# A change to a kernel

A Trainium2 kernel in raw Bass. Each change is traced through the code before it is run; then its result is given, and at the end why.

## The inputs

From the reference program:

~~~python
D_MODEL = 1024
BATCH = 1
SEQ = 1024
DEPTH = 1
ML_H = 4
ML_HD = D_MODEL // 8
ML_W = ML_H * ML_HD
ML_CONV = 4
ML_CHUNK = 64
ATT_H = 8
ATT_KV = 2
ATT_HD = 64
ATT_W = ATT_H * ATT_HD
WINDOW = 128
ATT_BLOCK = WINDOW
ROPE_THETA = 10000.0
MIX_W = ML_W + ATT_W
IN_COLS = 4 * ML_W + 2 * ML_H + ATT_W + 2 * ATT_KV * ATT_HD
D_FF = 2816
FFN_CONV = 3
N_MOD = 6
RMS_EPS = 1e-6
HEAD_DIM = 64
N_Q_HEADS = 8
N_KV_HEADS = 2
Q_PER_KV = N_Q_HEADS // N_KV_HEADS
ATTN_WIDTH = N_Q_HEADS * HEAD_DIM
KV_WIDTH = N_KV_HEADS * HEAD_DIM
ROPE_PAIRS = HEAD_DIM // 4
Q_BLOCK = 128
POOL_WINDOWS = (2, 4, 8, 16)
N_POOL_GROUPS = len(POOL_WINDOWS)
POOL_WIDTH = D_MODEL - ATTN_WIDTH
POOL_GROUP_DIM = POOL_WIDTH // N_POOL_GROUPS
MIX_WIDTH = ATTN_WIDTH + POOL_WIDTH
IN_WIDTH = ATTN_WIDTH + 2 * KV_WIDTH + POOL_WIDTH
D_FF_2 = ((8 * D_MODEL // 3 + 255) // 256) * 256
GRID_W = 64
EPS = 1e-6
_drawn_inputs = setup_inputs
def setup_inputs(seed=0):
    out = dict(first_inputs(seed))
    for name, value in second_inputs(seed + 1).items():
        if name != "x":
            out[name + "_2"] = value
    return out
def setup_inputs(seed=0):
    import zlib
    import numpy as np
    out = dict(_drawn_inputs(seed))
    spreads = {}
    factors = {'pre_mix_g': 3.751,
     'ml_conv_b': 8.0,
     'ml_i_b': 200.0,
     'ml_norm_g': 7.46,
     'attn_sinks': 8.0,
     'attn_norm_g': 4.042,
     'post_mix_g': 3.787,
     'pre_ffn_g': 2.773,
     'ffn_conv_b': 6.994,
     'post_ffn_g': 3.962,
     'norm1_g_2': 2.774,
     'q_norm_g_2': 8.0,
     'k_norm_g_2': 8.0,
     'pool_b_2': 6.442,
     'pool_scale_2': 3.127,
     'norm2_g_2': 7.709}
    for name, (base, spread) in spreads.items():
        noise = np.random.default_rng([zlib.crc32(name.encode()), seed]).standard_normal(out[name].shape)
        drawn = base * np.exp(spread * noise) if base else spread * noise
        out[name] = __import__('jax').numpy.asarray(drawn.astype(out[name].dtype))
    for name, factor in factors.items():
        out[name] = (out[name] * factor).astype(out[name].dtype)
    return out
~~~

## The kernel

This version passes the check below. Parts that the changes do not touch are left out, as marked.

~~~python
import math
from contextlib import ExitStack
import concourse.bass as bass
from concourse import mybir
F32 = mybir.dt.float32
F32R = mybir.dt.float32r
ALU = mybir.AluOpType
ACT = mybir.ActivationFunctionType
AX = mybir.AxisListType
P = 128
D = 1024
T = 1024
DK = D // P
NB = T // P
HALF = 512
FF = 2816
FT = FF // P
ML_H = 4
# ... lines 19 to 30 left out
N_FF = 3 * FT
# ... lines 32 to 49 left out
    def __init__(self, off, i=None, per=0):
        self.off, self.i, self.per = off, i, per
    def __add__(self, k):
        return At(self.off + k, self.i, self.per)
    def val(self, mul=1, add=0):
        return self.off * mul + add if self.i is None else self.i * (self.per * mul) + (self.off * mul + add)
# ... lines 56 to 68 left out
    def __init__(self, eng, sem, start):
        self.eng, self.sem, self.n, self.box = eng, sem, start[0], start
# ... lines 71 to 80 left out
def block_kernel(nc, a, out):
    ctx = ExitStack()
    with ctx:
        def sb(name, shape, dt=F32):
            return ctx.enter_context(nc.sbuf_tensor(name, shape, dt))
        sems, cleared = {}, []
        def sem(name):
            if name not in sems:
                sems[name] = cleared.pop() if cleared else ctx.enter_context(nc.semaphore(name))
            return sems[name]
# ... lines 91 to 94 left out
                def _(pool):
                    for n in old:
                        pool.sem_clear(sems[n])
# ... lines 98 to 101 left out
        identF = sb("identF", [P, P])
        onesF = sb("onesF", [P, P])
# ... lines 104 to 107 left out
        selF = sb("selF", [ML_H, ML_H, P])
        small = sb("small", [P, 64])
        identR = sb("identR", [P, P], F32R)
        bandR = sb("bandR", [P, 2, 2 * P], F32R)
        gateR = sb("gateR", [P, 2, DK, 64], F32R)
# ... lines 113 to 118 stand in the diff
        gateF = sb("gateF", [P, DK, 64])
        FREE_KB = 71
        ATT_KB = 6
        with nc.sbuf_tensor("arena_lead", [P, (FREE_KB - 32 - ATT_KB) * 256], F32), \
             nc.sbuf_tensor("query_operand", [P, ATT_KB * 256], F32R) as att_r, \
             nc.sbuf_tensor("hid_hi", [P, 4, T], F32R) as hidhi, \
             nc.sbuf_tensor("hid_lo", [P, 4, T], F32R) as hidlo:
            pass
        arena = sb("arena", [P, FREE_KB * 256])
        def ar(kb, *shape):
            n = 1
            for s in shape:
                n *= s
            v = arena[:, kb * 256:kb * 256 + n]
            if len(shape) == 2:
                return v.rearrange("p (a b) -> p a b", b=shape[1])
            return v
        ps = [ctx.enter_context(nc.psum_tensor(f"ps{i}", [P, T], F32)) for i in range(4)]
        up, down = ps[0:2], ps[2:4]
        x_park = nc.dram_tensor("x_park", (P, DK, T), F32, kind="Internal").ap()
        spill = nc.dram_tensor("spill", (P, 10, T), F32, kind="Internal").ap()
# ... lines 140 to 279 left out
                    def _(pool):
                        pool_prog(pool)
            n_up[0] += n
        def par_col(name, j=0, n=1):
            return par[:, PAR[name] + j:PAR[name] + j + n]
# ... lines 285 to 318 left out
        gbias, eps, sinks_in, csig = small[:, 18:19], small[:, 19:20], small[:, 24:32], small[:, 32:40]
# ... lines 320 to 324 left out
        squares, x_sums = ar(32, DK, T), up[0][:, :]
# ... lines 326 to 478 left out
        LN_EXP, EXP = "natural_log_exp_and_others", "exp_and_others"
# ... lines 480 to 493 left out
            def sp(self, sp):
                if self.park:
                    if self.y is not None:
                        sp.wait_ge(self.x_sum, DK)
                    sp.dma_start(x_park, self.src).then_inc(self.parked, 16)
            def act_rstd(self, act, r):
                nc.scalar.activation(self.rstd[r], self.sums[r], ACT.Ln, bias=eps, scale=1.0 / D).then_inc(self.log_done, 1)
                act.wait_ge(self.log_done, r + 1)
                nc.scalar.activation(self.rstd[r], self.rstd[r], ACT.Exp, scale=-0.5).then_inc(self.rstd_done, 1)
# ... lines 503 to 524 left out
            def pe(self, pe):
                if self.rounds == 2:
                    for k in range(DK):
                        pe.wait_ge(self.sq_done, k + 1)
                        sum_squares(self.sums[1], cbuf[:, k % 2, :], k == 0, k == DK - 1).then_inc(self.sum_done, 1)
# ... lines 530 to 568 left out
        qk, vt = ar(0, DK, T), ar(32, ML_H, T)
        hml = qk[:, 0:ML_H, :]
# ... lines 571 to 575 left out
        late_rows = (6 - ADA_FIRST) * DK
# ... lines 577 to 585 stand in the diff
        tables_in, raw_copied, rotated, rope_step = (sem("rope1_" + x) for x in ("tables", "copied", "rotated", "steps"))
        gate_sum, gate_row, rows_stored = sem("gate_sum"), sem("gate_rows"), sem("gate_rows_stored")
        g_dve, g_act, g_pe = sem("gates_vector"), sem("gates_scalar"), sem("gates_turned")
        gates_out = down[1]
# ... lines 590 to 592 left out
        def chunks(row):
            return row.rearrange("h (c t) -> h c t", t=P)
# ... lines 595 to 600 left out
        with nc.Block("w_in") as block:
# ... lines 602 to 616 left out
            def _(pe):
# ... lines 618 to 636 left out
                for t in range(2, N_IN):
                    pe.wait_ge(up_free, t + 1)
                    product(pe, up[t % 2], At(t))
# ... lines 640 to 651 stand in the diff
                        if seg:
                            pe.wait_ge(late_done, seg)
                        reduce_ada(down[1], seg * DK, late_acc[seg % 2]).then_inc(late_reduced, 1)
            @block.scalar
            def _(act):
# ... lines 657 to 659 left out
                for t in range(N_IN):
# ... lines 661 to 664 left out
                    if kind == "qkv":
                        if t >= 4:
                            act.wait_ge(spilled[t % 4], 16)
                        nc.scalar.activation(c, acc, ACT.Copy).then_inc(up_free, 1)
                        act.wait_ge(up_free, t + 3)
                        act.sem_inc(raw_copied, 1)
                    elif kind == "conv":
                        if t < 10:
                            act.wait_ge(spilled[t % 4], 32 if t >= 8 else 16)
                        nc.scalar.activation(c, acc, ACT.Identity, scale=conv_w(t - 6, 3),
                                             bias=par_col("ml_conv_b", t - 6)).then_inc(tap, 1)
                        act.wait_ge(up_free, t + 3)
# ... lines 677 to 683 stand in the diff
                        act.wait_ge(conv, 8)
                        nc.scalar.activation(c, acc, ACT.Sigmoid).then_inc(up_free, 1)
# ... lines 686 to 691 left out
                    if t == 2:
                        act.wait_ge(g_dve, 4)
# ... lines 694 to 702 left out
            def _(dve):
# ... lines 704 to 747 left out
                for t in range(N_IN):
# ... lines 749 to 758 left out
                    if kind_of(t) == "conv":
                        acc, c = up[t % 2], cbuf[:, t % 4, :]
                        dve.wait_ge(tap, t - 5)
                        for d in (1, 2, 3):
                            if d > 1:
                                dve.wait_ge(conv_step, 2 * (t - 6) + d - 1)
                            nc.vector.scalar_tensor_tensor(out=c[:, d:T], in0=acc[:, 0:T - d], scalar=conv_w(t - 6, 3 - d),
                                                           in1=c[:, d:T], op0=ALU.mult, op1=ALU.add)\
                              .then_inc(up_free if d == 3 else conv_step, 1)
# ... lines 768 to 775 stand in the diff
                        if k:
# ... lines 777 to 780 left out
                    for seg in late_closed(t - 2):
                        dve.wait_ge(late_reduced, seg + 1)
                        modulate(ADA_FIRST + seg, down[1][:, seg * DK:(seg + 1) * DK]).then_inc(late_done, 1)
# ... lines 784 to 788 left out
            def _(pool):
                for t, to in ((0, 8), (1, 9), (2, 4), (3, 5), (4, 6), (5, 7)):
                    if t == 1:
                        pool.wait_ge(raw_copied, 2)
# ... lines 793 to 841 stand in the diff
                    act.wait_ge(c_turned, c + 1)
                    if c >= 2:
# ... lines 844 to 871 stand in the diff
                    if c:
                        pe.wait_ge(c_tokens, c)
                        pe.wait_ge(c_weights, c)
                    for h in range(ML_H):
                        nc.tensor.transpose(ps_k[:, h, :], qk[:, 4 + h, tok(c)], identF[:, :])
                        nc.tensor.transpose(ps_v[:, h, :], vt[:, h, tok(c)], identF[:, :])
                        mm = nc.tensor.matmul(ps_s[:, h, :], qk[:, 4 + h, tok(c)], qk[:, h, tok(c)], start=True, stop=True)
# ... lines 879 to 968 stand in the diff
            t_sq, t_ss, t_log, t_rstd, t_nrm = (sem(name + x) for x in ("_sq", "_ss", "_log", "_rstd", "_normed"))
            t_kvq = sem(name + "_kvq")
            with nc.Block(name) as block:
                @block.sync
                def _(sp):
                    sp.dma_start(cos_t, a["rope"][:, 2 * table, :]).then_inc(t_in, 16)
                    sp.dma_start(sin_t, a["rope"][:, 2 * table + 1, :]).then_inc(t_in, 16)
                    if reload:
                        sp.dma_start(kvq, spill[:, 4:10, :]).then_inc(t_kvq, 16)
# ... lines 978 to 1028 left out
                def _(dve):
                    dve.wait_ge(t_in, 32)
                    for j in range(5):
                        if head_norm:
                            rstd = cbuf[:, 2 + j % 2, :]
                            dve.wait_ge(t_rstd, j + 1)
                            nc.vector.scalar_tensor_tensor(out=kvq[:, j, :], in0=kvq[:, j, :],
                                                           scalar=qg if j < 4 else kg, in1=rstd,
                                                           op0=ALU.mult, op1=ALU.mult).then_inc(t_nrm, 1)
# ... lines 1038 to 1040 left out
                        nc.vector.tensor_tensor(cbuf[:, j % 2, :], down[j % 2][:, :], sin_t, ALU.mult).then_inc(t_sin, 1)
                        nc.vector.tensor_tensor(kvq[:, j, :], kvq[:, j, :], cos_t, ALU.mult).then_inc(t_acc, 1)
                        dve.wait_ge(t_sin, j + 1)
                        dve.wait_ge(t_acc, 2 * j + 1)
                        nc.vector.tensor_tensor(kvq[:, j, :], kvq[:, j, :], cbuf[:, j % 2, :], ALU.add).then_inc(t_acc, 1)
# ... lines 1046 to 1086 stand in the diff
            ptile = ML_H * P
            vblocks = NB + pad // P
# ... lines 1089 to 1109 left out
            S = {x: sem(f"{name}_{x}") for x in (
                "keys", "vturned", "vhi", "vlo", "q_hi", "q_split", "scores", "stat", "neg_max", "exp", "sum", "recip",
                "scaled", "turned", "p_hi", "p_lo", "pv", "out_copy", "out", "band")}
# ... lines 1113 to 1119 stand in the diff
                                                 ACT.Copy).then_inc(S["keys"], 1)
                    for c in range(NB):
                        act.wait_ge(S["vturned"], c + 1)
                        nc.scalar.activation(vall[:, c + pad // P, :, 64:128],
                                             up[c % 2][:, 0:P].rearrange("p (g d) -> p g d", g=2),
                                             ACT.Copy).then_inc(S["vhi"], 1)
# ... lines 1126 to 1144 left out
                def _(pe):
                    for c in range(NB):
                        if c >= 2:
                            pe.wait_ge(S["vlo"], c - 1)
                        nc.tensor.transpose(up[c % 2][:, 0:P], va[:, c * P:(c + 1) * P],
                                            identF[:, :]).then_inc(S["vturned"], 1)
# ... lines 1151 to 1168 left out
            def tokens(n):
                return bass.ds(n.val(P), P)
# ... lines 1171 to 1189 left out
            def gr_closed(n, e):
                if not full:
                    return gr_before(n, e)
                return group_under(n, e) if closes(e) else None
# ... lines 1194 to 1203 stand in the diff
                        tok, q = tokens(n), qsts[n.off % 2]
                        ge(act, S["scores"], unit(n, 0), -per_n)
# ... lines 1206 to 1208 left out
                        nc.scalar.activation(qhi_odd[64:128, :, :], qa[64:128, :, tok], ACT.Copy).then_inc(S["q_hi"], 1)
                    def exponentials(n, e):
# ... lines 1211 to 1217 left out
                        else:
                            for r in range(4):
                                nc.scalar.activation(prob[sl][:, r * wk:(r + 1) * wk], up[sl][:, r * wk:(r + 1) * wk],
                                                     ACT.Exp, scale=SC, bias=st[:, sl, 4 + r:5 + r],
                                                     accum_out=st[:, sl, 8 + r:9 + r])
                            nc.scalar.activation(st[:, sl, 12:16], st[:, sl, 12:16], ACT.Exp).then_inc(S["exp"], 1)
# ... lines 1224 to 1226 left out
                    def body(n, more):
                        for e in range(per_n):
                            if e == 0 and more:
# ... lines 1230 to 1237 stand in the diff
                            for h in range(2):
                                act.wait_ge(S["turned"], u.val(2, h + 1))
                                nc.scalar.activation(half_of(pths[(e // units) % 2], e, h), half_src(h),
# ... lines 1241 to 1252 stand in the diff
                        nc.scalar.activation(otmp[0:64, :], ps_o[side(gr)][64:128, :], ACT.Copy).then_inc(S["out_copy"], 1)
                    query_blocks(act, ahead, body)
                @block.gpsimd
                def _(pool):
                    def band(n):
                        ge(pool, S["pv"], At(2 * n.off, n.i, 2 * n.per), -2)
# ... lines 1259 to 1266 stand in the diff
                        for e in range(per_n):
                            u, sl = unit(n, e), e % 2
                            pool.wait_ge(S["recip"], u.val(add=1))
                            q = 1 if full else 4
                            p = prob[sl].rearrange("p (r k) -> p r k", k=T // q)
                            nc.gpsimd.tensor_tensor(p, p, st[:, sl, 16:16 + q].unsqueeze(2).to_broadcast([P, q, T // q]),
# ... lines 1273 to 1282 stand in the diff
                    def scores(n, e, first=False):
# ... lines 1284 to 1288 left out
                        acc, q = up[e % 2], qsts[n.off % 2]
# ... lines 1290 to 1341 left out
                    def body(n, more):
                        for e in range(per_n):
# ... lines 1344 to 1346 left out
                            if group_under(n, e) is not None:
                                if full:
                                    part = e % units
                                    values(group_under(n, e), 1 - e // units, unit(n, e) + (-1),
# ... lines 1351 to 1360 stand in the diff
                @block.vector
                def _(dve):
# ... lines 1363 to 1404 left out
                    def outputs(n, gr, g):
                        dve.wait_ge(S["out_copy"], gr.val(add=1))
                        for half in range(2):
                            o_ = ps_o[side(gr)][0:64, :].rearrange("p (j s t) -> p j s t", s=2, t=P)[:, :, half, :]
                            t_ = otmp[0:64, :].rearrange("p (j s t) -> p j s t", s=2, t=P)[:, :, half, :]
                            ins = nc.vector.tensor_tensor(qa[64 * half:64 * half + 64, 2 * g:2 * g + 2, tokens(n)],
                                                          o_, t_, ALU.add)
                        ins.then_inc(S["out"], 1)
# ... lines 1413 to 1417 left out
                    def body(n, more):
                        for e in range(per_n):
# ... lines 1420 to 1427 left out
                            if gr is not None and full:
                                outputs(n if e >= units else n + (-1), gr, 1 - e // units)
                            elif gr is not None:
                                outputs(n if e else n + (-1), gr, ((e - 1) // units) % 2)
# ... lines 1432 to 1438 stand in the diff
        class Mix:
            def __init__(self):
                self.squared, self.summed, self.log_done, self.rstd_done = (
                    sem("mix_" + x) for x in ("squares", "sums", "logs", "rstd"))
                self.product = sem("mix_products")
                self.op_hi, self.op_lo = sem("mix_hi"), sem("mix_lo")
            def tile(self, j):
                return hml[:, j, :] if j < 4 else qa[:, j - 4, :]
            def sp(self, sp):
                pass
# ... lines 1449 to 1465 left out
            def pe(self, pe):
                for j in range(4):
                    pe.wait_ge(self.squared, j + 1)
                    sum_squares(down[1], cbuf[:, j, :], j == 0, j == 3).then_inc(self.summed, 1)
# ... lines 1470 to 1517 left out
        def feed_forward(name, base, y, conv_gelu, lead, x_again=None, y_squares=None):
            u0 = n_up[0]
            F = {x: sem(f"{name}_{x}") for x in ("tap", "step", "conv", "act", "prod", "phi", "plo", "dsum", "dfree", "zero")}
# ... lines 1521 to 1673 left out
                            dve.sem_inc(F["prod"], 1)
# ... lines 1675 to 1679 left out
                            nc.vector.tensor_tensor(cb(p, 1), cb(p, 1), cb(p, 0), ALU.mult).then_inc(F["prod"], 1)
# ... lines 1681 to 1730 left out
                    def _(pool):
                        add_squares(pool, y_squares[0], y_squares[1])
# ... lines 1733 to 1748 left out
            def __init__(self):
                self.loaded, self.given, self.step, self.mean = (
                    sem("pool_" + x) for x in ("in", "given", "steps", "means"))
                self.product, self.biased = sem("pool_out"), sem("pool_bias")
            def sp(self, sp):
                sp.dma_start(edge_t, a["edge"]).then_inc(self.loaded, 16)
                sp.dma_start(pool_wt, a["pool_w_2"][0].rearrange("g c d -> c g d")).then_inc(self.loaded, 16)
# ... lines 1756 to 1816 left out
            def __init__(self):
                self.op_hi, self.op_lo = sem("mix2_hi"), sem("mix2_lo")
            def tile(self, j):
                return qa[:, j, :] if j < 4 else pool_u[:, j - 4, :]
            def sp(self, sp):
                pass
            def pe(self, pe):
                pass
# ... lines 1825 to 1853 left out
        o_turn, o_copy, o_out = sem("out_turned"), sem("out_copied"), sem("out_stored")
# ... lines 1855 to 1858 left out
            def _(pe):
                for b in range(NB):
                    if b >= 2:
                        pe.wait_ge(o_copy, b - 1)
                    for k in range(DK):
                        mm = nc.tensor.transpose(up[b % 2][:, k * P:(k + 1) * P], xt[:, k, b * P:(b + 1) * P], identF[:, :])
                    mm.then_inc(o_turn, 1)
            @block.scalar
            def _(act):
                for b in range(NB):
                    act.wait_ge(o_turn, b + 1)
                    nc.scalar.activation(rows[:, b, :], up[b % 2][:, :], ACT.Copy).then_inc(o_copy, 1)
            @block.sync
            def _(sp):
                for b in range(NB):
                    sp.wait_ge(o_copy, b + 1)
                    sp.dma_start(out_v[b], rows[:, b, :]).then_inc(o_out, 16)
                sp.wait_ge(o_out, 16 * NB)
# ... lines 1877 to 1888 left out
    row = ((t // 64).astype(f)[None, :] * inv[:, None]).astype(f)
    col = ((t % 64).astype(f)[None, :] * inv[:, None]).astype(f)
    two = _np.tile(_np.concatenate([row, row, col, col]), (2, 1))
# ... lines 1892 to 1912 left out
~~~

## The check

Each version is built for the chip and then run in the instruction-level simulator with its race detector on. The run must end, and the outputs must be finite and agree with the reference within bounds. A version can fail by a data race, a semaphore race, a deadlock, NaN or inf, wrong values, a read of memory that it has not written, or a refusal by the build. The simulator fills memory that was never written with NaN and refuses most reads of bytes that still belong to an earlier tile. The race detector takes semaphore waits and drains, with what follows from them, as order. Queue order serves between TensorE's matmuls and transposes, except in the row-tile case below; on another engine it does not order a compute instruction's write after an earlier compute instruction's read, whatever the distance. It also counts as data races, when nothing orders them, two engines on one PSUM bank and 32-partition quadrant, reads included; two matmuls from different row tiles of one tiling mode into one bank and quadrant; and two Pool instructions in which different Q7 cores both read or both write the same 16 partitions, the cores being counted from each operand's start partition. A wait on an engine's compute instruction covers its earlier compute instructions. Most reads of SBUF or PSUM bytes last written under another tensor's name are refused, padding included.

## Change 1, to the kernel above

~~~diff
--- before.py
+++ after.py
@@ -113,6 +113,8 @@
         raw = sb("raw", [P, RAW, D])
         whi = sb("whi", [P, RING, D], F32R)
         wlo = sb("wlo", [P, RING, D], F32R)
+        with nc.sbuf_tensor("chunk_work", [P, DK * T], F32) as chunk_work:
+            pass
         hhi = sb("hhi", [P, DK, T], F32R)
         hlo = sb("hlo", [P, DK, T], F32R)
         cbuf = sb("cbuf", [P, 4, T])
@@ -577,9 +579,11 @@
         LATE_FROM = 8
         row_z, row_i, row_a, row_w, row_m, row_c = (
             arena[0:ML_H, kb * 256:kb * 256 + T] for kb in (32, 36, 40, 44, 60, 64))
-        cols = sb("key_columns", [P, 2, NB, ML_H])
+        col_space = gateF[:, :, :].rearrange("p a b -> p (a b)")
+        cols = col_space[:, 0:P].rearrange("p (a c h) -> p a c h", a=4, h=ML_H)
+        decay = col_space[:, P:P + ML_H * NB].rearrange("p (h c) -> p h c", c=NB)
         m0 = small[0:ML_H, 44:52]
-        rows_dram = nc.dram_tensor("gate_rows", (3, ML_H, T), F32, kind="Internal").ap()
+        rows_dram = nc.dram_tensor("gate_rows", (ML_H, T), F32, kind="Internal").ap()
         KEY_SCALE = math.log(float(P) ** -0.5)
         tap, conv, conv_step = sem("ml_tap"), sem("ml_conv"), sem("ml_conv_step")
         spilled = [sem(f"spilled{i}") for i in range(4)]
@@ -640,12 +644,15 @@
                     if 2 <= t <= 6:
                         rotate(t - 2)
                     if t == 6:
-                        pe.wait_ge(g_act, 4)
-                        for i, row in enumerate((row_i, row_z)):
+                        pe.wait_ge(g_act, 5)
+                        for i, row in enumerate((row_i, row_z, row_w, row_m)):
                             for c in range(NB):
                                 at = (i * NB + c) * ML_H
-                                mm = nc.tensor.transpose(gates_out[:, at:at + ML_H], row[:, c * P:(c + 1) * P],
-                                                         identF[0:ML_H, 0:ML_H])
+                                nc.tensor.transpose(gates_out[:, at:at + ML_H], row[:, c * P:(c + 1) * P],
+                                                    identF[0:ML_H, 0:ML_H])
+                        for h in range(ML_H):
+                            mm = nc.tensor.matmul(gates_out[:, P + h * NB:P + (h + 1) * NB], selF[:, h, :],
+                                                  chunks(row_w)[:, :, P - 1], start=True, stop=True)
                         mm.then_inc(g_pe, 1)
                     for seg in late_closed(t - 1):
                         pe.wait_ge(late_added, (seg + 1) * DK)
@@ -677,7 +684,7 @@
                         nc.scalar.activation(qk[:, t - 6, :], c, ACT.Silu).then_inc(conv, 1)
                     elif kind == "v":
                         if t == 14:
-                            act.wait_ge(rows_stored, 48)
+                            act.wait_ge(rows_stored, 16)
                             act.wait_ge(g_pe, 1)
                         nc.scalar.activation(vt[:, t - 14, :], acc, ACT.Copy).then_inc(up_free, 1)
                     else:
@@ -768,8 +775,9 @@
                     if t == 7:
                         dve.wait_ge(g_pe, 1)
                         nc.vector.tensor_copy(cols[:, :, :, :].rearrange("p a c h -> p (a c h)"),
-                                              gates_out[:, 0:2 * NB * ML_H]).then_inc(g_dve, 1)
-                        dve.wait_ge(rows_stored, 48)
+                                              gates_out[:, 0:P])
+                        nc.vector.tensor_copy(decay[:, :, :].rearrange("p h c -> p (h c)"),
+                                              gates_out[:, P:P + ML_H * NB]).then_inc(g_dve, 1)
                     for m in late_at(t):
                         k, seg = m % DK, m // DK
                         dve.wait_ge(late_loaded[m % 3], 16 * (m // 3 + 1))
@@ -793,49 +801,83 @@
                     else:
                         pool.wait_ge(rope_step, 3 * ROPED.index(t) + 3)
                     pool.dma_start(spill[:, to, :], cbuf[:, t % 4, :]).then_inc(spilled[t % 4], 16)
-                pool.wait_ge(g_act, 5)
-                for r, row in enumerate((row_a, row_w, row_m)):
-                    pool.dma_start(rows_dram[r], row).then_inc(rows_stored, 16)
+                pool.wait_ge(g_dve, 8)
+                pool.dma_start(rows_dram, row_a).then_inc(rows_stored, 16)
                 for t in range(18, N_IN):
                     pool.wait_ge(up_free, t + 3)
                     pool.dma_start(spill[:, t - 18, :], cbuf[:, t % 4, :]).then_inc(spilled[t % 4], 16)
-                pool.wait_ge(rows_stored, 48)
+                pool.wait_ge(rows_stored, 16)
                 for i in range(4):
                     pool.wait_ge(spilled[i], 16 * (3 if i < 2 else 2))
         n_up[0] += N_IN
         def heads(v, width=P):
             return v.rearrange("p (h t) -> p h t", t=width)
-        queries, weights_, key_tok, value_tok, value_w, bc_a, bc_w, bc_m = ([None, None] for _ in range(8))
-        for i in range(2):
-            queries[i], weights_[i] = heads(cbuf[:, i, 0:512]), heads(cbuf[:, i, 512:1024])
-            key_tok[i] = heads(cbuf[:, 2, 512 * i:512 * i + 512])
-            value_w[i] = heads(ar(48 + 4 * i, 1024), 2 * P)
-            bc_a[i], bc_w[i], bc_m[i] = (heads(ar(56 + 6 * i + 2 * r, 512)) for r in range(3))
-        value_tok = [heads(ar(68, 512)), heads(gateF[:, :, :].rearrange("p a b -> p (a b)"))]
-        state = heads(cbuf[:, 3, :], 2 * P)
-        ps_num, ps_den, ps_s = heads(up[0][:, 0:512]), up[1][:, 0:512], heads(up[1][:, 512:1024])
-        ps_k, ps_v, ps_u = heads(down[0][:, 0:512]), heads(down[0][:, 512:1024]), down[1]
+        VA = P + 1
+        work_at = [0]
+        def work(*shape):
+            n, at = math.prod(shape), work_at[0]
+            work_at[0] += n
+            v = chunk_work[:, at:at + n]
+            return v.rearrange("p (a b) -> p a b", b=shape[1]) if len(shape) == 2 else v
+        weights_, key_tok, gate_tok = ([work(ML_H, P) for _ in range(2)] for _ in range(3))
+        value_tok, value_w, numer = ([work(ML_H, VA) for _ in range(2)] for _ in range(3))
+        state, squares_c = work(ML_H, VA), work(ML_H, P)
+        stats = [[work(ML_H) for _ in range(6)] for _ in range(2)]
+        row_bc = ar(48, ML_H, T)
+        ps_heads = [up[h // 2][:, (h % 2) * HALF:(h % 2) * HALF + 3 * VA].rearrange("p (a b) -> p a b", b=VA)
+                    for h in range(ML_H)]
+        ps_k, ps_v = heads(down[0][:, 0:512]), heads(down[0][:, 512:1024])
+        ps_s, ps_t = heads(down[1][:, 0:512]), heads(down[1][:, 512:1024])
         qa = ar(16, 4, T)
         ka, va = ar(32, T), ar(36, T)
         kvq = ar(16, 6, T)
-        rows_in = [sem("chunk_rows0"), sem("chunk_rows1")]
-        c_turned, c_tokens, c_arg, c_exp, c_query, c_weights, c_ones = (
-            sem("chunk_" + x) for x in ("turned", "tokens", "exponents", "exps", "queries", "weights", "decays"))
-        c_main, c_update, c_read, c_den, c_den_free, c_state, c_zero, c_done, kvq_in = (
-            sem("chunk_" + x) for x in ("outputs", "update", "read", "den", "den_free", "state", "zero", "done", "kvq"))
+        rows_in = [sem(f"chunk_rows{i}") for i in range(NB // 2)]
+        gate_in, kvq_in = [sem("chunk_gates0"), sem("chunk_gates1")], sem("chunk_kvq")
+        c_turned, c_tokens, c_arg, c_exp, c_weights, c_values, c_gain = (
+            sem("chunk_" + x) for x in ("turned", "tokens", "exponents", "exps", "weights", "values", "gains"))
+        c_inter, c_main, c_update, c_out = (sem("chunk_" + x) for x in ("inter", "outputs", "update", "out_turned"))
+        c_state, c_zero, c_num, c_den, c_sq, c_var, c_log, c_rstd, c_scaled, c_done = (
+            sem("chunk_" + x) for x in ("state", "zero", "numerators", "den", "squares", "var", "logs", "rstd", "scaled",
+                                        "done"))
         with nc.Block("ml_chunks") as block:
             def tok(c):
                 return slice(c * P, (c + 1) * P)
             @block.sync
             def _(sp):
-                for c in range(NB):
-                    if c >= 2:
-                        sp.wait_ge(c_done, c - 1)
-                    for r, v in enumerate((bc_a, bc_w, bc_m)):
-                        sp.dma_start(v[c % 2], rows_dram[r][:, tok(c)].partition_broadcast(P)).then_inc(rows_in[c % 2], 16)
+                for c in range(0, NB, 2):
+                    two = slice(c * P, (c + 2) * P)
+                    sp.dma_start(row_bc[:, :, two], rows_dram[:, two].partition_broadcast(P)).then_inc(rows_in[c // 2], 16)
+                    if c == 0:
+                        for b in range(2):
+                            sp.dma_start(gate_tok[b], spill[:, 0:4, tok(b)]).then_inc(gate_in[b], 16)
+                for c in range(2, NB):
+                    sp.wait_ge(c_done, c - 1)
+                    sp.dma_start(gate_tok[c % 2], spill[:, 0:4, tok(c)]).then_inc(gate_in[c % 2], 16)
                 sp.wait_ge(c_turned, NB)
                 sp.dma_start(kvq, spill[:, 4:10, :]).then_inc(kvq_in, 16)
                 sp.wait_ge(kvq_in, 16)
+            @block.gpsimd
+            def _(pool):
+                def values(c):
+                    pool.wait_ge(c_tokens, c + 1)
+                    if c >= 2:
+                        pool.wait_ge(c_update, c - 1)
+                    nc.gpsimd.tensor_tensor(value_w[c % 2], value_tok[c % 2],
+                                            cols[:, 1, c, :].unsqueeze(2).to_broadcast([P, ML_H, VA]),
+                                            ALU.mult).then_inc(c_values, 1)
+                def gains_of(c):
+                    pool.wait_ge(gate_in[c % 2], 16 * (c // 2 + 1))
+                    nc.gpsimd.tensor_tensor(gate_tok[c % 2], gate_tok[c % 2],
+                                            par_col("ml_norm_g", 0, 4).unsqueeze(2).to_broadcast([P, ML_H, P]),
+                                            ALU.mult).then_inc(c_gain, 1)
+                nc.gpsimd.memset(value_tok[0][:, :, P:VA], 1.0)
+                nc.gpsimd.memset(value_tok[1][:, :, P:VA], 1.0).then_inc(c_zero, 1)
+                pool.wait_ge(c_zero, 2)
+                values(0)
+                gains_of(0)
+                for c in range(1, NB):
+                    values(c)
+                    gains_of(c)
             @block.scalar
             def _(act):
                 def tokens(c):
@@ -844,28 +886,36 @@
                         act.wait_ge(c_update, c - 1)
                         act.wait_ge(c_main, c - 1)
                     nc.scalar.activation(key_tok[c % 2], ps_k, ACT.Copy)
-                    nc.scalar.activation(value_tok[c % 2], ps_v, ACT.Copy)
-                    for h in range(ML_H):
-                        ins = nc.scalar.activation(value_w[c % 2][:, h, 0:P], ps_v[:, h, :], ACT.Identity,
-                                                   scale=cols[:, 1, c, h:h + 1])
-                    ins.then_inc(c_tokens, 1)
+                    nc.scalar.activation(value_tok[c % 2][:, :, 0:P], ps_v, ACT.Copy).then_inc(c_tokens, 1)
                 def exponentials(c):
                     act.wait_ge(c_arg, c + 1)
                     w = weights_[c % 2]
                     for h in range(ML_H):
                         ins = nc.scalar.activation(w[:, h, :], w[:, h, :], ACT.Exp, bias=cols[:, 0, c, h:h + 1])
                     ins.then_inc(c_exp, 1)
+                def squares_of(c):
+                    act.wait_ge(c_num, c + 1)
+                    for h in range(ML_H):
+                        ins = nc.scalar.activation(squares_c[:, h, :], numer[c % 2][:, h, 0:P], ACT.Square,
+                                                   accum_out=stats[c % 2][1][:, h:h + 1])
+                    ins.then_inc(c_sq, 1)
+                def rstd(c):
+                    v = stats[c % 2][2]
+                    act.wait_ge(c_var, 2 * c + 2)
+                    nc.scalar.activation(v, v, ACT.Ln, bias=eps, scale=1.0 / P).then_inc(c_log, 1)
+                    act.wait_ge(c_log, c + 1)
+                    nc.scalar.activation(v, v, ACT.Exp, scale=-0.5).then_inc(c_rstd, 1)
                 nc.scalar.preload_act_table_set(LN_EXP)
-                exponentials(0)
                 tokens(0)
                 tokens(1)
+                exponentials(0)
                 for c in range(NB):
                     if c + 1 < NB:
                         exponentials(c + 1)
-                    act.wait_ge(c_main, c + 1)
-                    nc.scalar.activation(hml[:, :, tok(c)], ps_num, ACT.Copy).then_inc(c_read, 1)
+                    squares_of(c)
                     if c + 2 < NB:
                         tokens(c + 2)
+                    rstd(c)
             @block.tensor
             def _(pe):
                 def turn(c):
@@ -879,90 +929,130 @@
                     mm.then_inc(c_turned, 1)
                 def update(c):
                     pe.wait_ge(c_tokens, c + 1)
-                    pe.wait_ge(c_ones, c + 1)
+                    pe.wait_ge(c_values, c + 1)
                     if c:
                         pe.wait_ge(c_state, c)
                     for h in range(ML_H):
-                        mm = nc.tensor.matmul(ps_u[:, h * 256:h * 256 + 256], key_tok[c % 2][:, h, :],
-                                              value_w[c % 2][:, h, :], start=True, stop=True)
+                        mm = nc.tensor.matmul(ps_heads[h][:, 2, :], key_tok[c % 2][:, h, :], value_w[c % 2][:, h, :],
+                                              start=True, stop=True)
                     mm.then_inc(c_update, 1)
                 def outputs(c):
+                    if c:
+                        pe.wait_ge(c_state, c)
+                        pe.wait_ge(c_num, c)
+                    else:
+                        pe.wait_ge(c_zero, 2)
+                    for h in range(ML_H):
+                        mm = nc.tensor.matmul(ps_heads[h][:, 1, :], qk[:, h, tok(c)], state[:, h, :], start=True, stop=True)
+                    mm.then_inc(c_inter, 1)
                     pe.wait_ge(c_weights, c + 1)
-                    pe.wait_ge(c_query, c + 1)
                     pe.wait_ge(c_tokens, c + 1)
+                    for h in range(ML_H):
+                        mm = nc.tensor.matmul(ps_heads[h][:, 0, :], weights_[c % 2][:, h, :], value_tok[c % 2][:, h, :],
+                                              start=True, stop=True)
+                    mm.then_inc(c_main, 1)
+                def turn_back(c):
+                    pe.wait_ge(c_scaled, c + 1)
                     if c:
-                        pe.wait_ge(c_read, c)
-                        pe.wait_ge(c_den_free, c)
-                        pe.wait_ge(c_state, c)
-                    else:
-                        pe.wait_ge(c_zero, 1)
-                    w, q = weights_[c % 2], queries[c % 2]
+                        pe.wait_ge(c_done, c)
                     for h in range(ML_H):
-                        nc.tensor.matmul(ps_num[:, h, :], value_tok[c % 2][:, h, :], w[:, h, :], start=True, stop=False)
-                        nc.tensor.matmul(ps_num[:, h, :], state[:, h, 0:P], q[:, h, :], start=False, stop=True)
-                    nc.tensor.matmul(ps_den, onesF[:, :], w.rearrange("p h t -> p (h t)"), start=True, stop=False,
-                                     skip_group_check=True)
-                    for h in range(ML_H):
-                        mm = nc.tensor.matmul(heads(ps_den)[:, h, :], state[:, h, P:2 * P], q[:, h, :], start=False,
-                                              stop=(h == ML_H - 1), skip_group_check=True)
-                    mm.then_inc(c_main, 1)
+                        mm = nc.tensor.transpose(ps_t[:, h, :], numer[c % 2][:, h, 0:P], identF[:, :])
+                    mm.then_inc(c_out, 1)
                 turn(0)
+                turn(1)
                 update(0)
-                turn(1)
                 for c in range(NB):
                     outputs(c)
                     if c + 2 < NB:
                         turn(c + 2)
                     if c + 1 < NB:
                         update(c + 1)
+                    if c:
+                        turn_back(c - 1)
+                turn_back(NB - 1)
             @block.vector
             def _(dve):
                 def exponents(c):
-                    dve.wait_ge(rows_in[c % 2], 48 * (c // 2 + 1))
+                    dve.wait_ge(rows_in[c // 2], 16)
                     if c >= 2:
                         dve.wait_ge(c_main, c - 1)
-                    nc.vector.tensor_tensor(weights_[c % 2], bc_a[c % 2],
+                    nc.vector.tensor_tensor(weights_[c % 2], row_bc[:, :, tok(c)],
                                             causal[:, :].unsqueeze(1).to_broadcast([P, ML_H, P]), ALU.add).then_inc(c_arg, 1)
-                    nc.vector.tensor_tensor(queries[c % 2], qk[:, 0:4, tok(c)], bc_w[c % 2], ALU.mult).then_inc(c_query, 1)
-                    if c >= 2:
-                        dve.wait_ge(c_update, c - 1)
-                    nc.vector.tensor_copy(value_w[c % 2][:, :, P:2 * P],
-                                          cols[:, 1, c, :].unsqueeze(2).to_broadcast([P, ML_H, P])).then_inc(c_ones, 1)
                 def weigh(c):
                     dve.wait_ge(c_exp, c + 1)
                     dve.wait_ge(c_turned, c + 1)
                     nc.vector.tensor_tensor(weights_[c % 2], weights_[c % 2], ps_s, ALU.mult).then_inc(c_weights, 1)
-                nc.vector.memset(cbuf[:, 3, :], 0.0).then_inc(c_zero, 1)
-                exponents(0)
-                exponents(1)
-                weigh(0)
-                dve.wait_ge(c_zero, 1)
-                for c in range(NB):
-                    if c + 1 < NB:
-                        weigh(c + 1)
-                    w, m = bc_w[c % 2], bc_m[c % 2]
-                    m_flat = m.rearrange("p h t -> p (h t)")
+                def new_state(c):
                     dve.wait_ge(c_update, c + 1)
-                    dve.wait_ge(c_main, c + 1)
+                    dve.wait_ge(c_inter, c + 1)
                     if c:
                         dve.wait_ge(c_state, c)
                     for h in range(ML_H):
                         ins = nc.vector.scalar_tensor_tensor(out=state[:, h, :], in0=state[:, h, :],
-                                                             scalar=w[:, h, P - 1:P],
-                                                             in1=ps_u[:, h * 256:h * 256 + 256], op0=ALU.mult,
-                                                             op1=ALU.add)
+                                                             scalar=decay[:, h, c:c + 1], in1=ps_heads[h][:, 2, :],
+                                                             op0=ALU.mult, op1=ALU.add)
                     ins.then_inc(c_state, 1)
-                    nc.vector.tensor_tensor(m_flat, ps_den, m_flat, ALU.max).then_inc(c_den, 1)
-                    dve.wait_ge(c_den, 3 * c + 1)
-                    nc.vector.scalar_tensor_tensor(out=m_flat, in0=ps_den, scalar=-1.0, in1=m_flat, op0=ALU.mult,
-                                                   op1=ALU.max).then_inc(c_den_free, 1)
-                    dve.wait_ge(c_den_free, c + 1)
-                    nc.vector.reciprocal(m_flat, m_flat).then_inc(c_den, 2)
-                    dve.wait_ge(c_den, 3 * c + 3)
-                    dve.wait_ge(c_read, c + 1)
-                    nc.vector.tensor_tensor(hml[:, :, tok(c)], hml[:, :, tok(c)], m, ALU.mult).then_inc(c_done, 1)
+                def numerators(c):
+                    n = numer[c % 2]
+                    dve.wait_ge(c_main, c + 1)
+                    if c >= 2:
+                        dve.wait_ge(c_out, c - 1)
+                    for h in range(ML_H):
+                        nc.vector.tensor_copy(n[:, h, :], ps_heads[h][:, 0, :]).then_inc(c_den, 1)
+                    for h in range(ML_H):
+                        dve.wait_ge(c_den, 7 * c + h + 1)
+                        ins = nc.vector.scalar_tensor_tensor(out=n[:, h, :], in0=ps_heads[h][:, 1, :],
+                                                             scalar=cols[:, 2, c, h:h + 1], in1=n[:, h, :],
+                                                             op0=ALU.mult, op1=ALU.add)
+                    ins.then_inc(c_num, 1)
+                def denominators(c):
+                    n, r = numer[c % 2], stats[c % 2][0]
+                    d = n[:, :, P]
+                    dve.wait_ge(c_num, c + 1)
+                    nc.vector.scalar_tensor_tensor(out=r, in0=d, scalar=-1.0, in1=d, op0=ALU.mult,
+                                                   op1=ALU.max).then_inc(c_den, 1)
+                    dve.wait_ge(c_den, 7 * c + 5)
+                    nc.vector.tensor_tensor(r, r, cols[:, 3, c, :], ALU.max).then_inc(c_den, 1)
+                    dve.wait_ge(c_den, 7 * c + 6)
+                    nc.vector.reciprocal(r, r).then_inc(c_den, 1)
+                def variance(c):
+                    r, q, v = stats[c % 2][0:3]
+                    dve.wait_ge(c_den, 7 * c + 7)
+                    dve.wait_ge(c_sq, c + 1)
+                    nc.vector.tensor_tensor(v, q, r, ALU.mult).then_inc(c_var, 1)
+                    dve.wait_ge(c_var, 2 * c + 1)
+                    nc.vector.tensor_tensor(v, v, r, ALU.mult).then_inc(c_var, 1)
+                def scale(c):
+                    n, r, v = numer[c % 2][:, :, 0:P], stats[c % 2][0], stats[c % 2][2]
+                    dve.wait_ge(c_rstd, c + 1)
+                    nc.vector.tensor_tensor(v, v, r, ALU.mult).then_inc(c_scaled_by, 1)
+                    dve.wait_ge(c_scaled_by, c + 1)
+                    nc.vector.tensor_tensor(n, n, v.unsqueeze(2).to_broadcast([P, ML_H, P]), ALU.mult)\
+                      .then_inc(c_scaled, 1)
+                def gated(c):
+                    dve.wait_ge(c_out, c + 1)
+                    dve.wait_ge(c_gain, c + 1)
+                    nc.vector.tensor_tensor(hml[:, :, tok(c)], ps_t, gate_tok[c % 2], ALU.mult).then_inc(c_done, 1)
+                c_scaled_by = sem("chunk_scale")
+                nc.vector.memset(state, 0.0).then_inc(c_zero, 1)
+                exponents(0)
+                exponents(1)
+                weigh(0)
+                for c in range(NB):
+                    if c + 1 < NB:
+                        weigh(c + 1)
+                    new_state(c)
+                    numerators(c)
+                    denominators(c)
+                    if c:
+                        scale(c - 1)
                     if c + 2 < NB:
                         exponents(c + 2)
+                    variance(c)
+                    if c:
+                        gated(c - 1)
+                scale(NB - 1)
+                gated(NB - 1)
         cos_t, sin_t = ar(40, T), ar(44, T)
         def rope_stage(name, table, rot, reload, head_norm, also=None):
             t_in, t_rot, t_sin, t_acc = sem(name + "_in"), sem(name + "_rotated"), sem(name + "_sin"), sem(name + "_sum")
@@ -1046,41 +1136,7 @@
         gflat = gateR[:, :, :, :].rearrange("p i a b -> p (i a b)")
         qhi_odd = att_r[:, 1024:1536].rearrange("p (j t) -> p j t", t=P)
         hflat, lflat = hhi[:, :, :].rearrange("p k t -> p (k t)"), hlo[:, :, :].rearrange("p k t -> p (k t)")
-        class Heads:
-            def __init__(self):
-                self.gates_in, self.squared, self.summed, self.log_done, self.rstd_done, self.normed, self.gated = (
-                    sem("heads_" + x) for x in ("gates_in", "squares", "sums", "logs", "rstd", "normed", "gated"))
-                self.turn = sem("heads_turn")
-                self.gates = ar(48, ML_H, T)
-                self.sq, self.rstd = heads(cbuf[:, 3, 0:512]), heads(cbuf[:, 3, 512:1024])
-                self.acc = down[1][:, 512:1024]
-            def tok(self, n):
-                return bass.ds(n.val(P), P)
-            def sp(self, sp):
-                sp.dma_start(self.gates, spill[:, 0:4, :]).then_inc(self.gates_in, 16)
-            def act_square(self, act, n):
-                nc.scalar.activation(self.sq, hml[:, :, self.tok(n)], ACT.Square).then_inc(self.squared, 1)
-            def act_rstd(self, act, n):
-                act.wait_ge(self.summed, n.val(add=1))
-                if n.off > 0 or n.i is not None:
-                    act.wait_ge(self.gated, n.val())
-                nc.scalar.activation(self.rstd, heads(self.acc), ACT.Ln, bias=eps, scale=1.0 / P).then_inc(self.log_done, 1)
-                act.wait_ge(self.log_done, n.val(add=1))
-                nc.scalar.activation(self.rstd, self.rstd, ACT.Exp, scale=-0.5).then_inc(self.rstd_done, 1)
-            def pe(self, pe, n):
-                pe.wait_ge(self.squared, n.val(add=1))
-                nc.tensor.matmul(self.acc, onesF[:, :], cbuf[:, 3, 0:512], start=True, stop=True).then_inc(self.summed, 1)
-            def pool(self, pool, n):
-                h, gate = hml[:, :, self.tok(n)], self.gates[:, :, self.tok(n)]
-                gain = par_col("ml_norm_g", 0, 4).unsqueeze(2).to_broadcast([P, ML_H, P])
-                nc.gpsimd.tensor_tensor(gate, gate, gain, ALU.mult)
-                pool.wait_ge(self.rstd_done, n.val(add=1))
-                pool.sem_inc(self.turn, 1)
-                nc.gpsimd.tensor_tensor(h, h, self.rstd, ALU.mult).then_inc(self.normed, 1)
-                pool.wait_ge(self.normed, n.val(add=1))
-                pool.sem_inc(self.turn, 1)
-                nc.gpsimd.tensor_tensor(h, h, gate, ALU.mult).then_inc(self.gated, 1)
-        def attention(name, full, also=None):
+        def attention(name, full):
             pad = 0 if full else P
             nkc = NB if full else 2
             wk = nkc * P
@@ -1113,7 +1169,7 @@
             with nc.Block(name + "_keys") as block:
                 @block.scalar
                 def _(act):
-                    nc.scalar.preload_act_table_set(LN_EXP if also else EXP)
+                    nc.scalar.preload_act_table_set(EXP if full else LN_EXP)
                     for g in range(2):
                         for r in range(2):
                             nc.scalar.activation(khh[64 * r:64 * r + 64, g, pad:kn], ka[64 * g:64 * g + 64, :],
@@ -1194,10 +1250,6 @@
             def side(gr):
                 return (gr.off % 2) if full else 0
             with nc.Block(name) as block:
-                if also:
-                    @block.sync
-                    def _(sp):
-                        also.sp(sp)
                 @block.scalar
                 def _(act):
                     def stage_queries(n):
@@ -1230,8 +1282,6 @@
                                 stage_queries(n + 1)
                             if e + 1 < per_n or more:
                                 exponentials(n, e + 1)
-                            if also and e == 1 and (n.off > 0 or n.i is not None):
-                                also.act_rstd(act, n + (-1))
                             u, gr = unit(n, e), group(n, e)
                             if e % units == 0:
                                 ge(act, S["pv"], gr, -1)
@@ -1241,12 +1291,8 @@
                                                      ACT.Copy).then_inc(S["p_hi"], 1)
                             if gr_closed(n, e) is not None:
                                 copy_out(gr_closed(n, e))
-                        if also:
-                            also.act_square(act, n)
                         if not more:
                             copy_out(group(n, per_n - 1))
-                            if also:
-                                also.act_rstd(act, n)
                     def copy_out(gr):
                         act.wait_ge(S["pv"], gr.val(add=1))
                         ge(act, S["out"], gr)
@@ -1259,8 +1305,6 @@
                         nc.gpsimd.tensor_copy(vband[n.off % 2],
                                               lflat[:, bass.ds(n.val(384), 768)]).then_inc(S["band"], 1)
                     def ahead():
-                        if also:
-                            pool.wait_ge(also.gates_in, 16)
                         if not full:
                             band(At(0))
                     def body(n, more):
@@ -1273,10 +1317,6 @@
                                                     ALU.mult).then_inc(S["scaled"], 1)
                         if not full and more:
                             band(n + 1)
-                        if also and (n.off > 0 or n.i is not None):
-                            also.pool(pool, n + (-1))
-                        if also and not more:
-                            also.pool(pool, n)
                     query_blocks(pool, ahead, body)
                 @block.tensor
                 def _(pe):
@@ -1351,10 +1391,6 @@
                                            range(2 * part, 2 * part + 2))
                                 else:
                                     values(gr_before(n, e), ((e - 1) // units) % 2, unit(n, e) + (-1))
-                            if also and e == 0 and (n.off > 0 or n.i is not None):
-                                also.pe(pe, n + (-1))
-                        if also and not more:
-                            also.pe(pe, n)
                         if not more:
                             values(group(n, per_n - 1), 1, unit(n, per_n - 1))
                     query_blocks(pe, ahead, body)
@@ -1432,7 +1468,7 @@
                         if not more:
                             outputs(n, group(n, per_n - 1), 1)
                     query_blocks(dve, ahead, body)
-        attention("attn", False, Heads())
+        attention("attn", False)
         lasting = ("weights_loaded0", "weights_loaded1", "weights_hi", "weights_lo", "tiles_multiplied", "up_free",
                    "dve_step", "spilled0", "spilled1", "spilled2", "spilled3", "gate_rows_stored")
         recycle("clear_mixers", lasting)
~~~

### Trace

1. Hunks in order.
 - `chunk_work` `[P, 8192]` F32 is opened and closed before `hhi`, so it shares `hhi`'s bytes.
 - `cols` and `decay` become views of `gateF`; `rows_dram` shrinks to `(ML_H, T)`.
 - PE at t == 6 waits `g_act` 5, turns four rows and adds four `selF` matmuls into `gates_out` columns 0:160.
 - ScalarE at t == 14 waits `rows_stored` 16.
 - VectorE at t == 7 makes two copies and loses its `rows_stored` wait.
 - Pool waits `g_dve` 8 and stores only `row_a`.
 - `ml_chunks` is rewritten: new work buffers, `ps_heads` in `up`, `ps_k/ps_v` in `down[0]`, `ps_s/ps_t` in `down[1]`, new semaphores, and a Pool program.
 - `Heads` and every `also` branch of `attention` go.

2. Does `work` fit? `weights_`, `key_tok` and `gate_tok` take 6 × 512 = 3072. `value_tok`, `value_w` and `numer` take 6 × 4 × 129 = 3096. State 516, squares 512 and stats 12 × 4 = 48 bring it to 7244, below 8192.

3. `gateF` has 512 elements per partition. `cols` takes 0:128 (4·8·4) and `decay` 128:160. Both are written under the name `gateF` by the t == 7 copies, before the chunk block reads them. The readers of the gate weights are in left-out lines.

4. The gate rows. `vt` at 32 KB overwrites `row_z, row_i, row_a, row_w` from t == 14. ScalarE waits `rows_stored` 16 (`row_a` stored) and `g_pe` 1 (all PE reads of z, i, w, m). That part closes. Whether `g_dve` reaches 8, and whether `row_a` is finished by then, stands in left-out lines. The `selF` matmul has K = 4, M = 128, N = 8 and lands in columns 128:160, the same bank as before. VectorE waits `g_pe` 1 before copying.

5. First writes in the chunk block. `weights_` is written by `exponents`, `key_tok` and columns 0:P of `value_tok` by ScalarE, column 128 of `value_tok` by the Pool memsets, `state` by the VectorE memset, `gate_tok` by DMA. `c_zero` gets one increment from Pool and one from VectorE, and both waiters ask for 2, so neither can pass on one alone. `row_bc` at 48 to 64 KB is loaded after the previous block. Nothing unwritten appears in the printed lines.

6. The PSUM layout. `ps_heads[h] = up[h // 2][:, (h % 2) * HALF : ... + 3 * VA]`. Each `up` tensor has 1024 fp32 columns, two banks; each head has one bank holding 387 of 512 columns. Slot 0 is the main output, slot 1 the inter-chunk output, slot 2 the state update. All span 128 partitions, hence all four quadrants. The column ranges are disjoint, but the Trainium skill's PSUM page says that two engines on one bank and quadrant collide even at disjoint columns. So each VectorE read of any slot must be ordered against PE writes to every slot of that head.

7. Chunk 0 on PE: `turn(0)`, `turn(1)`, `update(0)` (slot 2, `c_update` = 1), then `outputs(0)`. That waits `c_zero` 2, writes slot 1 for the four heads and gives `mm.then_inc(c_inter, 1)`. It then waits `c_weights` 1 and `c_tokens` 1 and writes slot 0 of heads 0 to 3, ending with `c_main` = 1.

8. Chunk 0 on VectorE: memset, `exponents(0)`, `exponents(1)`, `weigh(0)` (`c_weights` = 1), `weigh(1)` (needs `c_exp` 2 and `c_turned` 2), then `new_state(0)`. Its waits are `dve.wait_ge(c_update, c + 1)` and `dve.wait_ge(c_inter, c + 1)`; at c = 0 `c_state` is skipped. It then reads `ps_heads[h][:, 2, :]`. Does anything make it follow the slot 0 matmuls? `c_inter` = 1 fires on the last slot 1 matmul, which PE issues before the slot 0 ones, and `c_main` is not waited on until `numerators`.

9. Can the other direction order them, PE's slot 0 writes waiting for the read? They wait `c_weights` 1 and `c_tokens` 1. `c_weights` 1 comes from `weigh(0)`, earlier in the VectorE stream than `new_state(0)`; `c_tokens` 1 comes from ScalarE. Neither depends on `c_state`. So the VectorE read of bank h, slot 2, and the PE write to bank h, slot 0, are unordered both ways. `weigh(1)` between them waits on `exponentials(1)` and `turn(1)`, and neither waits on `c_main`. This is a PSUM bank conflict from chunk 0.

10. A middle trip, c = 3: `new_state(3)` waits `c_update` 4, `c_inter` 4 and `c_state` 3, while `outputs(3)`'s slot 0 matmuls need `c_weights` 4, given by `weigh(3)` one trip earlier. The same gap is open. At c = 7 there is no `weigh(8)`, and the gap stays.

11. A second place: `numerators(0)` reads slots 0 and 1 after `c_main` 1. PE goes on with `turn(2)` and `update(1)`. `update(1)` waits `c_tokens` 2, `c_values` 2 and `c_state` 1, then writes slot 2 of each bank. `c_state` 1 is given by `new_state(0)`, before `numerators(0)` in VectorE's stream, and `c_num` is first asked for in `outputs(1)`, after `update(1)`. So `update(1)` can write a bank that `numerators(0)` is reading.

12. The other banks. `ps_s` fills bank 0 of `down[1]` and `ps_t` bank 1, so `turn_back` does not meet `weigh`. `turn_back(c)` waits `c_done` c before overwriting `ps_t`, after `gated(c-1)` read it. `ps_k` and `ps_v` are rewritten only after `c_tokens`. These hold.

13. Does the block come to an end? Trip c of VectorE needs `c_main` c+1, which needs only earlier trips, and `c_out` c-1 from `turn_back(c-2)`, issued in PE trip c-1. `scale(c-1)` needs `c_rstd` c, which ScalarE gives in trip c-1; there `tokens(c+1)` before it needs `turn(c+1)`, which wants `c_weights` c, already given. `c_den` counts 4 + 3 = 7 per chunk, as its waits use. No cycle is seen.

14. The removed `Heads`: the increments and waits of its eight semaphores all sit in deleted lines, and the printed `attention` keeps no `also`. The table choice, `EXP if full else LN_EXP`, gives the first attention the set it had. Whether what `attention` reads in `hhi` is rewritten before its first read is in left-out lines.

15. Weighing. The unordered bank accesses of steps 8, 9 and 11 follow from printed waits and hold on any schedule for a detector that takes only semaphores and drains as order. The open points of steps 4 and 14 rest on unseen lines and rank below them. The forecast is a data race: VectorE in `new_state(0)` against PE's slot 0 matmuls of `outputs(0)`, on the banks of `up`.

Verdict before the run: it fails with a data race (chance of passing: 5 in 100).

### Result

The version deadlocked.

~~~text
DeadlockException: Deadlock detected!
simulate(): machine quiescent with 52 timeline(s) still parked — deadlock:
  core 0 I-2363: parked on SemWait { wait: SyncWait { sync_type: semaphore, id: 187, ant_name: Some("chunk_done"), wait_mode: sem_ge_imm, wait_value: Some(1), wait_reg: None }, receive_overhead_ns: 0 }
  core 0 I-2387: parked on SemWait { wait: SyncWait { sync_type: semaphore, id: 168, ant_name: Some("chunk_tokens"), wait_mode: sem_ge_imm, wait_value: Some(2), wait_reg: None }, receive_overhead_ns: 35 }
  core 0 I-2427: parked on SemWait { wait: SyncWait { sync_type: semaphore, id: 167, ant_name: Some("chunk_turned"), wait_mode: sem_ge_imm, wait_value: Some(2), wait_reg: None }, receive_overhead_ns: 8 }
[cut]
~~~

## Trying a fix

The message, cut after three of 52 waits, shows SyncE at `chunk_done` 1, Pool in `values(1)` at `chunk_tokens` 2 and ScalarE in `tokens(1)` at `chunk_turned` 2. PE's `turn(1)` gives that count, but waits `c_weights` 1. `weigh(0)` gives this after `c_exp` 1, and the change put `exponentials(0)` behind `tokens(1)`: a closed cycle. ScalarE must run `exponentials(0)` before `tokens(1)`; it needs only `c_arg` 1. Moving `turn(1)` on PE would not help, since it still needs `c_weights` 1. Steps 8 to 11 hold as well: `new_state(c)` must follow the slot 0 matmuls, so it waits `c_main` c + 1, and `update(c)` must follow `numerators(c - 1)`, so it waits `c_num` c.

~~~diff
--- before.py
+++ after.py
@@ -908,6 +908,6 @@
                 nc.scalar.preload_act_table_set(LN_EXP)
                 tokens(0)
+                exponentials(0)
                 tokens(1)
-                exponentials(0)
                 for c in range(NB):
                     if c + 1 < NB:
@@ -932,4 +932,5 @@
                     pe.wait_ge(c_values, c + 1)
                     if c:
+                        pe.wait_ge(c_num, c)
                         pe.wait_ge(c_state, c)
                     for h in range(ML_H):
@@ -986,4 +987,5 @@
                     dve.wait_ge(c_update, c + 1)
                     dve.wait_ge(c_inter, c + 1)
+                    dve.wait_ge(c_main, c + 1)
                     if c:
                         dve.wait_ge(c_state, c)
~~~

`exponentials(0)` now lets `weigh(0)` release `turn(1)`, and later turns have their weights one trip ahead. The added waits close no new cycle: `c_main` c + 1 needs only `weigh(c)`, and `c_num` c comes from the previous VectorE trip. They order every read of a head's bank against PE's writes. Left over are unseen lines: the gate counts, and the first reads of `hhi`, whose bytes `chunk_work` now shares. A pass is more likely than not. Chance of passing: 66 in 100.

The patched version passed the check.

The run confirms that the three hunks together pass; none was tested alone, and the patched version was not run on a chip. The patch cures the cycle, and its two waits remove the bank overlaps of steps 8 and 11. "needs only `weigh(c)`" is false: `c_main` also needs `c_tokens`, and from c = 1 `c_state` and `c_num`. "one trip ahead" is false: `turn(c + 2)` needs `weigh(c + 1)` of the same trip. The `c_inter` wait is now redundant.

## Why change 1 failed

A wait can pass only if the instruction that gives its count does not stand, through any engine's queue, behind that same wait. Each engine issues in order, so this cycle holds on every schedule. The old kernel issued `exponentials(0)` before both `tokens` calls, so `weigh(0)` could run.

A chip should hang too (not run): the waits are unsatisfiable, which the Trainium skill's page "Debugging Trainium Hangs" lists first among kernel-level causes.

The trace in hindsight. Step 7 listed "`turn(0)`, `turn(1)`, `update(0)`" without `turn`'s own waits, and step 8 wrote `weigh(0)` (`c_weights` = 1) as reached. Step 13 traced only trip c and said "No cycle is seen"; the waits of the prologue's calls were never followed to their increments.

Step 13 also says `turn(c+1)` wants `c_weights` c; it wants c+1. `weigh(c)` gives that in VectorE trip c-1, so the steady state still holds.

The bank conflicts of steps 8, 9 and 11 follow from the waits, but the failing version parks at `turn(1)` and never reaches `update(0)` or `outputs(0)`. Step 15's "hold on any schedule" is therefore false there. The patched version orders those banks by waits on `c_main` and `c_num`; no run had the new call order without them.

To carry over. When a change reorders calls in the prologue of a multi-engine block, expand each helper's own waits for the first two indices on every engine and follow each to its increment, before looking at races further on.
